# A change to a kernel

A Trainium2 kernel in Tile. Each change is traced through the code before it is run; then its result is given, and at the end why.

## The inputs

From the reference program:

~~~python
D_MODEL = 2048
BATCH = 1
SEQ = 256
DEPTH = 1
HEAD_DIM = 64
ATTN_HEADS = D_MODEL // 128
KV_HEADS = ATTN_HEADS // 4
Q_DIM = ATTN_HEADS * HEAD_DIM
KV_DIM = KV_HEADS * HEAD_DIM
WINDOW = 128
ATTN_BLOCK = 128
ROPE_THETA = 10000.0
D_INNER = D_MODEL
SSM_HEAD_DIM = 64
SSM_HEADS = D_INNER // SSM_HEAD_DIM
SSM_GROUPS = 4
D_STATE = 128
CONV_WIDTH = 4
CHUNK = 128
CONV_DIM = D_INNER + 2 * SSM_GROUPS * D_STATE
FFN_HIDDEN = -(-(8 * D_MODEL) // (3 * 256)) * 256
PLE_DIM = 256
IN_DIM = Q_DIM + 2 * KV_DIM + D_INNER + CONV_DIM + SSM_HEADS + 2 * D_MODEL
NORM_EPS = 1e-6
SSM_NORM_EPS = 1e-5
kernel_name = "hybrid_swa_sink_ssd_gated_block"
_drawn_inputs = setup_inputs
def setup_inputs(seed: int = 0) -> dict:
    key = jax.random.key(seed)
    ks = jax.random.split(key, 24)
    L = DEPTH
    ones_noise = lambda k, shape: 1.0 + 0.05 * jax.random.normal(k, shape, jnp.float32)
    dt0 = jnp.exp(jax.random.uniform(ks[5], (L, SSM_HEADS), jnp.float32, np.log(1e-3), np.log(1e-1)))
    return {
        "x": jax.random.normal(ks[0], (BATCH, SEQ, D_MODEL), jnp.float32),
        "p": jax.random.normal(ks[1], (DEPTH, BATCH, SEQ, PLE_DIM), jnp.float32),
        "positions": jnp.tile(jnp.arange(SEQ, dtype=jnp.int32)[None], (BATCH, 1)),
        "g_mix": ones_noise(ks[2], (L, D_MODEL)),
        "w_in": _dense(ks[3], (L, D_MODEL, IN_DIM), D_MODEL),
        "conv_w": _dense(ks[4], (L, CONV_WIDTH, CONV_DIM), CONV_WIDTH),
        "conv_b": 0.02 * jax.random.normal(ks[6], (L, CONV_DIM), jnp.float32),
        "dt_bias": dt0 + jnp.log(-jnp.expm1(-dt0)),
        "a_log": jnp.log(jax.random.uniform(ks[7], (L, SSM_HEADS), jnp.float32, 1.0, 16.0)),
        "d_skip": ones_noise(ks[8], (L, SSM_HEADS)),
        "g_ssd": ones_noise(ks[9], (L, D_INNER)),
        "sinks": 0.5 * jax.random.normal(ks[10], (L, ATTN_HEADS), jnp.float32),
        "w_attn_br": _dense(ks[11], (L, Q_DIM, D_MODEL), Q_DIM),
        "w_ssd_br": _dense(ks[12], (L, D_INNER, D_MODEL), D_INNER),
        "w_o": _dense(ks[13], (L, D_MODEL, D_MODEL), D_MODEL),
        "g_ffn": ones_noise(ks[14], (L, D_MODEL)),
        "w_gate": _dense(ks[15], (L, D_MODEL, FFN_HIDDEN), D_MODEL),
        "w_up": _dense(ks[16], (L, D_MODEL, FFN_HIDDEN), D_MODEL),
        "w_down": _dense(ks[17], (L, FFN_HIDDEN, D_MODEL), FFN_HIDDEN),
        "g_ple": ones_noise(ks[18], (L, D_MODEL)),
        "w_ple_gate": _dense(ks[19], (L, D_MODEL, D_MODEL), D_MODEL),
        "w_ple_proj": _dense(ks[20], (L, PLE_DIM, D_MODEL), PLE_DIM),
        "g_final": ones_noise(ks[21], (D_MODEL,)),
    }
def setup_inputs(seed=0):
    import zlib
    import numpy as np
    out = dict(_drawn_inputs(seed))
    spreads = {}
    factors = {'conv_b': 3.901, 'd_skip': 3.717, 'sinks': 8.0, 'g_ple': 7.485}
    for name, (base, spread) in spreads.items():
        noise = np.random.default_rng([zlib.crc32(name.encode()), seed]).standard_normal(out[name].shape)
        drawn = base * np.exp(spread * noise) if base else spread * noise
        out[name] = __import__('jax').numpy.asarray(drawn.astype(out[name].dtype))
    for name, factor in factors.items():
        out[name] = (out[name] * factor).astype(out[name].dtype)
    return out
~~~

## The kernel

This version passes the check below.

~~~python
from collections import deque
from contextlib import ExitStack
import numpy as np
import concourse.bass as bass
import concourse.tile as tile
from concourse import mybir
from concourse._compat import with_exitstack
from concourse.masks import make_identity
F32 = mybir.dt.float32
F32R = mybir.dt.float32r
I32 = mybir.dt.int32
AF = mybir.ActivationFunctionType
ALU = mybir.AluOpType
AX = mybir.AxisListType
P = 128
D = 2048
SEQ = 256
NT = SEQ // P
KD = D // P
NB = 512
HD = 64
NH = 16
NKV = 4
SSM_H = 32
GROUPS = 4
HPG = SSM_H // GROUPS
FFN = 5632
PLE = 256
QO, KO, ZO, XO, BO, CO, DTO, GAO, GSO = 0, 1024, 1536, 3584, 5632, 6144, 6656, 6688, 8736
V_GMIX, V_GSSD, V_GFFN, V_GPLE, V_CW, V_CB = 0, 16, 32, 48, 64, 160
NVEC = 184
R_DTB, R_ALOG, R_DSK, R_SINK = 0, 32, 64, 96
NROW = 112
WARM = 7
EPS = 1e-6
SSM_EPS = 1e-5
NEG = -1.0e30
ROPE_THETA = 10000.0
RND = 12582912.0
RND_MID = RND * 2.0 ** 9
RND_HIGH = RND * 2.0 ** 18
def _two_pi_parts():
    parts, rest = [], 2.0 * np.pi
    for _ in range(3):
        e = np.floor(np.log2(rest))
        q = 2.0 ** (e - 11)
        c = np.floor(rest / q) * q
        parts.append(float(c))
        rest -= c
    parts.append(float(np.float32(rest)))
    return parts
@with_exitstack
def block_kernel(ctx: ExitStack, tc: tile.TileContext, x, x_t, p_t, positions, vecs, rows, g_final,
                 w_in, w_attn_br, w_ssd_br, w_o, w_gate, w_up, w_down, w_ple_gate,
                 w_ple_proj, out):
    nc = tc.nc
    const = ctx.enter_context(tc.tile_pool(name="const", bufs=1))
    big_p = ctx.enter_context(tc.tile_pool(name="big", bufs=17))
    wraw_p = ctx.enter_context(tc.tile_pool(name="wraw", bufs=4))
    whi_p = ctx.enter_context(tc.tile_pool(name="whi", bufs=4))
    wlo_p = ctx.enter_context(tc.tile_pool(name="wlo", bufs=3))
    roll_p = ctx.enter_context(tc.tile_pool(name="roll", bufs=5))
    stat_p = ctx.enter_context(tc.tile_pool(name="stat", bufs=4))
    acc_p = ctx.enter_context(tc.tile_pool(name="acc", bufs=4, space=bass.MemoryType.PSUM))
    aux_p = ctx.enter_context(tc.tile_pool(name="aux", bufs=4, space=bass.MemoryType.PSUM))
    def big(shape, dtype=F32, name="big"):
        return big_p.tile(shape, dtype, name=name, tag="big")
    def roll(name="roll"):
        return roll_p.tile([P, NB], F32, name=name, tag="roll")
    def acc_tile():
        return acc_p.tile([P, NB], F32, name="acc", tag="acc")
    def aux_tile():
        return aux_p.tile([P, NB], F32, name="aux", tag="aux")
    side, heads = deque(), deque()
    def pump(n):
        for _ in range(n):
            for q in (side, heads):
                if q:
                    q.popleft()()
    def drain(*queues):
        for q in queues or (side,):
            while q:
                q.popleft()()
    def idle():
        pass
    ident = const.tile([P, P], F32, name="ident")
    make_identity(nc, ident)
    vec = const.tile([P, NVEC], F32, name="vec")
    row = const.tile([P, NROW], F32, name="row")
    def vcol(base, i):
        return vec[:, base + i:base + i + 1]
    def bcast_mid(ap, n):
        a, b = ap.shape
        return ap.unsqueeze(1).broadcast_to([a, n, b])
    def bcast_last(ap, n):
        a, b = ap.shape
        return ap.unsqueeze(2).broadcast_to([a, b, n])
    def split_to(dst, j0, ps, gains=None):
        if gains is None:
            nc.scalar.copy(out=dst[:, 0, j0:j0 + 2, :], in_=ps)
            nc.vector.tensor_tensor(out=dst[:, 1, j0:j0 + 2, :], in0=ps,
                                    in1=dst[:, 0, j0:j0 + 2, :].bitcast(F32), op=ALU.subtract)
        else:
            for j in range(2):
                nc.scalar.activation(out=dst[:, 0, j0 + j, :], in_=ps[:, j, :], func=AF.Copy,
                                     scale=gains[j])
                nc.vector.scalar_tensor_tensor(out=dst[:, 1, j0 + j, :], in0=ps[:, j, :],
                                               scalar=gains[j],
                                               in1=dst[:, 0, j0 + j, :].bitcast(F32),
                                               op0=ALU.mult, op1=ALU.subtract)
    def transpose_pair(src, col0, dst, j0, gains=None):
        ps = aux_tile().rearrange("p (j t) -> p j t", j=2)
        for j in range(2):
            for t in range(NT):
                c = col0 + j * P
                nc.tensor.transpose(out=ps[:, j, t * P:(t + 1) * P], in_=src[t][:, c:c + P],
                                    identity=ident)
        split_to(dst, j0, ps, gains)
    def feat_tiles(n, name):
        return [big([P, 2, 4, SEQ], F32R, name=name) for _ in range(n)]
    def stat(tiles, k):
        return tiles[k // 4][:, 0, k % 4, :], tiles[k // 4][:, 1, k % 4, :]
    def mean_parts(n, eps, name):
        m = const.tile([P, NT, n + 1], F32, name=name)
        nc.vector.memset(m[:, :, n:n + 1], eps)
        return m
    mhalf = const.tile([P, NT], F32, name="mhalf")
    nc.gpsimd.memset(mhalf, -0.5)
    def rsqrt_mean(parts, out_r):
        n = out_r.shape[1]
        s = stat_p.tile([P, NT], F32, name="rms_s")[:, :n]
        nc.vector.tensor_reduce(out=s, in_=parts, op=ALU.add, axis=AX.X)
        nc.gpsimd.tensor_tensor(out=out_r, in0=s, in1=mhalf[:, :n], op=ALU.pow)
    def nblock(w, col0, lhs, nk, subs=((0, NB),), pumps=1, before=None, kc=2):
        width = sum(s[1] for s in subs)
        accs = [[acc_tile() for _ in range(NT)] for _ in subs]
        for c in range(nk // kc):
            if before is not None:
                before(c)
            wr = wraw_p.tile([P, kc, width], F32, name="wr", tag="wr")
            nc.sync.dma_start(
                out=wr, in_=w[c * kc * P:(c + 1) * kc * P, col0:col0 + width].rearrange(
                    "(k p) n -> p k n", p=P))
            wh = whi_p.tile([P, kc, width], F32R, name="wh", tag="wh")
            nc.scalar.copy(out=wh, in_=wr)
            wl = wlo_p.tile([P, kc, width], F32R, name="wl", tag="wl")
            nc.vector.tensor_tensor(out=wl, in0=wr, in1=wh.bitcast(F32), op=ALU.subtract)
            for kk in range(kc):
                k = kc * c + kk
                hi, lo = lhs(k)
                for si, (s0, sn) in enumerate(subs):
                    for t in range(NT):
                        o = accs[si][t][:, :sn]
                        ts = slice(t * P, (t + 1) * P)
                        cs = slice(s0, s0 + sn)
                        nc.tensor.matmul(o, hi[:, ts], wh[:, kk, cs], start=(k == 0), stop=False)
                        nc.tensor.matmul(o, hi[:, ts], wl[:, kk, cs], start=False, stop=False)
                        nc.tensor.matmul(o, lo[:, ts], wh[:, kk, cs], start=False,
                                         stop=(k == nk - 1))
            pump(pumps)
        return accs
    warm = roll("warm")
    nc.vector.memset(warm, 0.0)
    wps = aux_tile()
    for _ in range(WARM):
        nc.tensor.matmul(wps[:, 0:P], warm[:, 0:P], warm[:, P:2 * P], start=True, stop=True)
    nc.scalar.dma_start(out=vec, in_=vecs)
    warm_act = stat_p.tile([P, 2], F32, name="warm_act")
    nc.gpsimd.memset(warm_act, 0.0)
    nc.scalar.copy(out=warm_act, in_=warm_act)
    xT = [big([P, 8, SEQ], F32, name="xT") for _ in range(2)]
    sq = big([P, 2, 2, SEQ], F32, name="sq")
    ones = const.tile([P, 2], F32, name="ones")
    nc.vector.memset(ones, 1.0)
    pos_i = const.tile([P, NT], I32, name="pos_i")
    upper = const.tile([P, P], F32, name="upper")
    nc.gpsimd.memset(upper, 1.0)
    nc.gpsimd.affine_select(out=upper, in_=upper, compare_op=ALU.is_ge, fill=0.0, base=0,
                            pattern=[[1, P]], channel_multiplier=-1)
    below = const.tile([P, P], F32, name="below")
    nc.gpsimd.memset(below, 1.0)
    nc.gpsimd.affine_select(out=below, in_=below, compare_op=ALU.is_ge, fill=0.0, base=-1,
                            pattern=[[-1, P]], channel_multiplier=1)
    below_r = const.tile([P, P], F32R, name="below_r")
    nc.vector.tensor_copy(out=below_r, in_=below)
    amask = const.tile([P, 2 * P], F32, name="amask")
    nc.gpsimd.memset(amask, 0.0)
    nc.gpsimd.affine_select(out=amask, in_=amask, compare_op=ALU.is_ge, fill=NEG, base=-1,
                            pattern=[[1, 2 * P]], channel_multiplier=-1)
    nc.gpsimd.affine_select(out=amask, in_=amask, compare_op=ALU.is_ge, fill=NEG, base=P,
                            pattern=[[-1, 2 * P]], channel_multiplier=1)
    invf = const.tile([P, HD // 2], F32, name="invf")
    for i in range(HD // 2):
        f = float(np.float32(ROPE_THETA) ** np.float32(-i * 2.0 / HD))
        nc.gpsimd.memset(invf[:, i:i + 1], f)
    uT = feat_tiles(4, "uT")
    r1 = const.tile([P, NT], F32, name="r1")
    ssq1 = mean_parts(1, EPS, "ssq1")
    def fetch_x(i):
        ks = slice(2 * i % 8, 2 * i % 8 + 2)
        nc.sync.dma_start(out=xT[i // 4][:, ks, :], in_=x_t[:, 2 * i:2 * i + 2, :])
    def load_u(k):
        ks = slice(k % 8 & ~1, (k % 8 & ~1) + 2)
        xk = xT[k // 8][:, ks, :]
        if k % 2 == 0:
            fetch_x(k // 2)
            split_to(uT[k // 4], k % 4, xk, [vcol(V_GMIX, k), vcol(V_GMIX, k + 1)])
            return
        if k == 13:
            nc.gpsimd.dma_start(out=row, in_=rows.partition_broadcast(P))
            nc.gpsimd.dma_start(out=pos_i, in_=positions)
        nc.scalar.activation(out=sq[:, min(k // 2, 1)], in_=xk, func=AF.Square, scale=D ** -0.5)
        if k > 1:
            nc.gpsimd.tensor_tensor(out=sq[:, 0], in0=sq[:, 0], in1=sq[:, 1], op=ALU.add)
        if k == KD - 1:
            nc.gpsimd.tensor_tensor(out=sq[:, 0, 0], in0=sq[:, 0, 0], in1=sq[:, 0, 1], op=ALU.add)
            token_sums()
    def token_sums():
        ps = aux_tile()
        for t in range(NT):
            nc.tensor.matmul(ps[:, 2 * t:2 * t + 2], sq[:, 0, 0, t * P:(t + 1) * P], ones,
                             start=True, stop=True)
        nc.vector.tensor_copy(out=ssq1[:, :, 0:1], in_=ps[:, 0:4].rearrange("p (t a) -> p t a", t=NT)[:, :, 0:1])
        rsqrt_mean(ssq1, r1)
    def lhs_u(k):
        return stat(uT, k)
    def evac_rows(ps, width, col0, dst, r):
        for t in range(NT):
            nc.scalar.activation(out=dst[t][:, col0:col0 + width], in_=ps[t][:, :width],
                                 func=AF.Copy, scale=r[:, t:t + 1])
    def conv_pair(src, col0, ctile, acc):
        ps = aux_tile().rearrange("p (j t) -> p j t", j=2)
        for j in range(2):
            for t in range(NT):
                c = col0 + j * P
                nc.tensor.transpose(out=ps[:, j, t * P:(t + 1) * P], in_=src[t][:, c:c + P],
                                    identity=ident)
        for j in range(2):
            def tap(i):
                return vcol(V_CW, i * 24 + ctile + j)
            nc.scalar.activation(out=acc[:, j, :], in_=ps[:, j, :], func=AF.Identity,
                                 scale=tap(3), bias=vcol(V_CB, ctile + j))
            for sh in (1, 2, 3):
                nc.vector.scalar_tensor_tensor(out=acc[:, j, sh:], in0=ps[:, j, :SEQ - sh],
                                               scalar=tap(3 - sh), in1=acc[:, j, sh:],
                                               op0=ALU.mult, op1=ALU.add)
    bcT = big([P, 2, GROUPS, SEQ], F32, name="bcT")
    bc_acc = {}
    brow = const.tile([P, GROUPS, P], F32, name="brow")
    def queue_bc(which, src, nt0=0):
        def pair(i):
            def run():
                if i == 0:
                    bc_acc[which] = big([P, 4, SEQ], F32, name="cacc")
                a = bc_acc[which]
                conv_pair(src, i * 2 * P, 16 + 4 * which + 2 * i, a[:, 2 * i:2 * i + 2, :])
                if i == 1:
                    nc.scalar.activation(out=bcT[:, which], in_=a, func=AF.Silu)
            return run
        side.extend((pair(0), idle, pair(1)) + (idle,) * 8)
        if which == 0:
            def tr():
                ps = aux_tile().rearrange("p (g n) -> p g n", g=GROUPS)
                for g in range(GROUPS):
                    nc.tensor.transpose(out=ps[:, g, :], in_=bcT[:, 0, g, 0:P], identity=ident)
                nc.scalar.copy(out=brow, in_=ps)
            side.append(tr)
    accs = nblock(w_in, BO, lhs_u, KD, pumps=0, before=load_u, kc=1)
    xb = [roll("xb") for _ in range(NT)]
    evac_rows(accs[0], NB, 0, xb, r1)
    queue_bc(0, xb)
    rot = const.tile([P, NT, 2, HD // 2], F32, name="rot")
    def make_rot():
        pos_f = stat_p.tile([P, NT], F32, name="pos_f")
        nc.vector.tensor_copy(out=pos_f, in_=pos_i)
        ang = stat_p.tile([P, NT, HD // 2], F32, name="ang")
        nc.vector.tensor_tensor(out=ang, in0=bcast_last(pos_f, HD // 2),
                                in1=bcast_mid(invf, NT), op=ALU.mult)
        k = stat_p.tile([P, NT, HD // 2], F32, name="rot_k")
        kh = stat_p.tile([P, NT, HD // 2], F32, name="rot_kh")
        km = stat_p.tile([P, NT, HD // 2], F32, name="rot_km")
        inv2pi = 1.0 / (2.0 * np.pi)
        c1, c2, c3, c4 = _two_pi_parts()
        def rnd(o, i, m):
            nc.vector.tensor_scalar(out=o, in0=i, scalar1=m, scalar2=None, op0=ALU.add)
            nc.vector.tensor_scalar(out=o, in0=o, scalar1=-m, scalar2=None, op0=ALU.add)
        def less(kk, c):
            nc.vector.scalar_tensor_tensor(out=ang, in0=kk, scalar=-c, in1=ang, op0=ALU.mult,
                                           op1=ALU.add)
        nc.vector.tensor_scalar(out=k, in0=ang, scalar1=inv2pi, scalar2=None, op0=ALU.mult)
        rnd(k, k, RND)
        rnd(kh, k, RND_HIGH)
        nc.vector.tensor_tensor(out=k, in0=k, in1=kh, op=ALU.subtract)
        rnd(km, k, RND_MID)
        nc.vector.tensor_tensor(out=k, in0=k, in1=km, op=ALU.subtract)
        for kk, c in ((kh, c1), (km, c1), (kh, c2), (k, c1), (km, c2), (kh, c3), (k, c2),
                      (km, c3), (kh, c4), (k, c3), (km, c4), (k, c4)):
            less(kk, c)
        nc.vector.tensor_scalar(out=k, in0=ang, scalar1=inv2pi, scalar2=None, op0=ALU.mult)
        rnd(k, k, RND)
        for c in (c1, c2, c3, c4):
            less(k, c)
        nc.vector.tensor_scalar(out=kh, in0=ang, scalar1=float(np.pi / 2), scalar2=None,
                                op0=ALU.add)
        nc.vector.tensor_scalar(out=km, in0=kh, scalar1=float(np.pi), scalar2=-2.0 * np.pi,
                                op0=ALU.is_gt, op1=ALU.mult)
        nc.vector.tensor_tensor(out=kh, in0=kh, in1=km, op=ALU.add)
        lim = 3.1415925
        for a, o in ((kh, 0), (ang, 1)):
            nc.vector.tensor_scalar(out=a, in0=a, scalar1=lim, scalar2=-lim, op0=ALU.min,
                                    op1=ALU.max)
            nc.scalar.activation(out=rot[:, :, o, :], in_=a, func=AF.Sin)
        for t in range(NT):
            nc.vector.tensor_scalar(out=rot[:, t], in0=rot[:, t], scalar1=r1[:, t:t + 1],
                                    scalar2=None, op0=ALU.mult)
    side.append(make_rot)
    W2 = (NB + SSM_H) // 2
    accs = nblock(w_in, CO, lhs_u, KD, subs=((0, W2), (W2, W2)), kc=1)
    cb = [roll("cb") for _ in range(NT)]
    dtv = const.tile([P, NT, SSM_H], F32, name="dtv")
    for t in range(NT):
        nc.vector.scalar_tensor_tensor(out=dtv[:, t], in0=accs[1][t][:, W2 - SSM_H:W2],
                                       scalar=r1[:, t:t + 1],
                                       in1=row[:, R_DTB:R_DTB + SSM_H],
                                       op0=ALU.mult, op1=ALU.add)
    evac_rows(accs[0], W2, 0, cb, r1)
    for t in range(NT):
        nc.vector.tensor_scalar(out=cb[t][:, W2:], in0=accs[1][t][:, :NB - W2],
                                scalar1=r1[:, t:t + 1], scalar2=None, op0=ALU.mult)
    dt = const.tile([P, NT, SSM_H], F32, name="dt")
    av = const.tile([P, NT, SSM_H], F32, name="av")
    ahi = const.tile([P, NT, SSM_H], F32R, name="ahi")
    alo = const.tile([P, NT, SSM_H], F32R, name="alo")
    dstate = const.tile([P, SSM_H], F32, name="dstate")
    eacs = const.tile([P, SSM_H], F32, name="eacs")
    def make_dt():
        def t3(name):
            return stat_p.tile([P, NT, SSM_H], F32, name=name, tag="dtmp")
        e = t3("dt_e")
        nc.vector.tensor_scalar(out=e, in0=dtv, scalar1=-1.0, scalar2=None, op0=ALU.mult)
        nc.vector.tensor_tensor(out=e, in0=e, in1=dtv, op=ALU.min)
        nc.scalar.activation(out=e, in_=e, func=AF.Exp)
        s = t3("dt_s")
        nc.vector.tensor_scalar(out=s, in0=e, scalar1=2.0, scalar2=None, op0=ALU.add)
        nc.vector.reciprocal(out=s, in_=s)
        nc.vector.tensor_tensor(out=s, in0=s, in1=e, op=ALU.mult)
        s2 = t3("dt_s2")
        nc.vector.tensor_tensor(out=s2, in0=s, in1=s, op=ALU.mult)
        nc.vector.tensor_scalar(out=e, in0=s2, scalar1=1.0 / 17.0, scalar2=None, op0=ALU.mult)
        for n in (15, 13, 11, 9, 7, 5, 3):
            nc.vector.scalar_tensor_tensor(out=e, in0=e, scalar=1.0 / n, in1=s2, op0=ALU.add,
                                           op1=ALU.mult)
        nc.vector.scalar_tensor_tensor(out=e, in0=e, scalar=1.0, in1=s, op0=ALU.add,
                                       op1=ALU.mult)
        nc.vector.tensor_scalar(out=s, in0=dtv, scalar1=0.0, scalar2=None, op0=ALU.max)
        nc.vector.scalar_tensor_tensor(out=dt, in0=e, scalar=2.0, in1=s, op0=ALU.mult,
                                       op1=ALU.add)
        ea = stat_p.tile([P, SSM_H], F32, name="ea")
        nc.scalar.activation(out=ea, in_=row[:, R_ALOG:R_ALOG + SSM_H], func=AF.Exp)
        nc.vector.scalar_tensor_tensor(out=av, in0=dt, scalar=-1.0, in1=bcast_mid(ea, NT),
                                       op0=ALU.mult, op1=ALU.mult)
        nc.vector.tensor_copy(out=ahi, in_=av)
        nc.vector.tensor_tensor(out=alo, in0=av, in1=ahi.bitcast(F32), op=ALU.subtract)
    def make_decays():
        ps = aux_tile()
        nc.tensor.matmul(ps[:, 0:SSM_H], below, av[:, 0, :], start=True, stop=True)
        nc.tensor.matmul(ps[:, SSM_H:2 * SSM_H], upper, av[:, 1, :], start=True, stop=True)
        nc.scalar.activation(out=dstate, in_=ps[:, 0:SSM_H], func=AF.Exp)
        nc.scalar.activation(out=eacs, in_=ps[:, SSM_H:2 * SSM_H], func=AF.Exp)
    side.extend((make_dt, idle, idle, idle, make_decays))
    queue_bc(1, cb)
    yT = feat_tiles(4, "yT")
    ssq2 = mean_parts(GROUPS, SSM_EPS, "ssq2")
    GW = HPG * HD
    mix = {}
    def hslice(g):
        return slice(g * HPG, (g + 1) * HPG)
    def queue_decay(g):
        builds, products = [], []
        for c in range(NT):
            def build(c=c):
                rr = big([P, 2, HPG, P], F32R, name="dec_in")
                mix[g, c, "rr"] = rr
                for i, a in ((0, ahi), (1, alo)):
                    nc.gpsimd.tensor_tensor(out=rr[:, i], in0=bcast_mid(upper, HPG),
                                            in1=bcast_last(a[:, c, hslice(g)].bitcast(F32), P),
                                            op=ALU.mult)
            def mats(c=c):
                rr = mix.pop((g, c, "rr"))
                if c == 0:
                    mix[g, "m"] = big([P, NT, HPG, P], F32, name="dec")
                m = mix[g, "m"]
                for h in range(2):
                    ps = aux_tile()
                    hs = slice(h * 4, h * 4 + 4)
                    for i in range(2):
                        nc.tensor.matmul(ps, below_r, rr[:, i, hs, :], start=(i == 0),
                                         stop=(i == 1))
                    nc.scalar.activation(out=m[:, c, hs, :], in_=ps, func=AF.Exp)
                cs = slice(c * P, (c + 1) * P)
                ps = aux_tile()
                nc.tensor.matmul(ps[:, :P], bcT[:, 0, g, cs], bcT[:, 1, g, cs], start=True,
                                 stop=True)
                cbm = stat_p.tile([P, P], F32, name="cbm")
                nc.vector.tensor_tensor(out=cbm, in0=ps[:, :P], in1=upper, op=ALU.mult)
                nc.gpsimd.tensor_tensor(out=m[:, c], in0=m[:, c], in1=bcast_mid(cbm, HPG),
                                        op=ALU.mult)
            builds.append(build)
            products.append(mats)
        side.extend((builds[0], idle, builds[1], idle, products[0], idle, products[1]))
    def queue_xs(g, src):
        def conv(i):
            def run():
                if i == 0:
                    mix[g, "xc"] = big([P, 4, SEQ], F32, name="xc")
                xc = mix[g, "xc"]
                conv_pair(src, i * 2 * P, 4 * g + 2 * i, xc[:, 2 * i:2 * i + 2, :])
                if i == 1:
                    nc.scalar.activation(out=xc, in_=xc, func=AF.Silu)
            return run
        def rows_of(t):
            def run():
                xc = mix[g, "xc"]
                if t == 0:
                    mix[g, "xd"] = big([P, NT, 2, GW], F32, name="xd")
                xd = mix[g, "xd"]
                ps = aux_tile()
                for i in range(4):
                    nc.tensor.transpose(out=ps[:, i * P:(i + 1) * P],
                                        in_=xc[:, i, t * P:(t + 1) * P], identity=ident)
                psh = ps.rearrange("p (e d) -> p e d", e=HPG)
                for i, s in ((0, dt[:, t, hslice(g)]),
                             (1, row[:, R_DSK + g * HPG:R_DSK + (g + 1) * HPG])):
                    nc.vector.tensor_tensor(
                        out=xd[:, t, i].rearrange("p (e d) -> p e d", e=HPG), in0=psh,
                        in1=bcast_last(s, HD), op=ALU.mult)
                if t == 0:
                    xs = mix[g, "sz"][:, 2]
                    nc.gpsimd.tensor_tensor(
                        out=xs.rearrange("p (e d) -> p e d", e=HPG),
                        in0=xd[:, 0, 0].rearrange("p (e d) -> p e d", e=HPG),
                        in1=bcast_last(dstate[:, hslice(g)], HD), op=ALU.mult)
            return run
        def states():
            ps = aux_tile()
            nc.tensor.matmul(ps, brow[:, g, :], mix[g, "sz"][:, 2], start=True, stop=True)
            nc.scalar.copy(out=mix[g, "sz"][:, 3], in_=ps)
        def diag(t):
            def run():
                xd, m = mix[g, "xd"], mix[g, "m"]
                ps = aux_tile()
                for e in range(HPG):
                    es = slice(e * HD, (e + 1) * HD)
                    nc.tensor.matmul(ps[:, es], m[:, t, e, :], xd[:, t, 0, es], start=True,
                                     stop=True)
                nc.vector.tensor_tensor(out=xd[:, t, 1], in0=ps, in1=xd[:, t, 1], op=ALU.add)
                if t == 1:
                    po = aux_tile()
                    nc.tensor.matmul(po, bcT[:, 1, g, P:SEQ], mix[g, "sz"][:, 3], start=True,
                                     stop=True)
                    nc.vector.tensor_tensor(
                        out=xd[:, 1, 0].rearrange("p (e d) -> p e d", e=HPG),
                        in0=po.rearrange("p (e d) -> p e d", e=HPG),
                        in1=bcast_last(eacs[:, hslice(g)], HD), op=ALU.mult)
                    nc.gpsimd.tensor_tensor(out=xd[:, 1, 1], in0=xd[:, 1, 1], in1=xd[:, 1, 0],
                                            op=ALU.add)
            return run
        def gate():
            xd, sz = mix[g, "xd"], mix.pop((g, "sz"))
            for t in range(NT):
                nc.gpsimd.tensor_tensor(out=xd[:, t, 1], in0=xd[:, t, 1], in1=sz[:, t],
                                        op=ALU.mult)
                junk = roll("junk")
                nc.scalar.activation(out=junk, in_=xd[:, t, 1], func=AF.Square, scale=D ** -0.5,
                                     accum_out=ssq2[:, t, g:g + 1])
        def flip(i):
            def run():
                xd = mix[g, "xd"]
                transpose_pair([xd[:, t, 1] for t in range(NT)], i * 2 * P, yT[g], 2 * i,
                               [vcol(V_GSSD, 4 * g + 2 * i + j) for j in range(2)])
            return run
        side.extend((conv(0), conv(1), idle, idle, rows_of(0), rows_of(1), idle, states, diag(0),
                     diag(1), gate, idle, flip(0), flip(1)))
    qrot = big([P, NT, NH, HD], F32, name="qrot")
    kk = big([P, 2, NKV * SEQ], F32, name="kk")
    krot = kk[:, 0, :NT * NKV * HD].rearrange("p (t h d) -> p t h d", t=NT, h=NKV)
    kT = kk[:, 1].rearrange("p (h k) -> p h k", h=NKV)
    vz = [big([P, NT, NKV, 2, 2, HD], F32R, name="vz") for _ in range(2)]
    for v in vz:
        nc.gpsimd.memset(v.bitcast(F32), 0.0)
    def rope(ps, t, dst):
        pv = ps.rearrange("p (h a d) -> p h a d", h=4, a=2)
        cosb = rot[:, t, 0].unsqueeze(1).unsqueeze(1).broadcast_to([P, 4, 2, HD // 2])
        sinb = bcast_mid(rot[:, t, 1], 4)
        dv = dst.rearrange("p h (a d) -> p h a d", a=2)
        tmp = roll("rtmp")[:, :4 * HD].rearrange("p (h a d) -> p h a d", h=4, a=2)
        nc.vector.tensor_tensor(out=dv, in0=pv, in1=cosb, op=ALU.mult)
        nc.vector.tensor_tensor(out=tmp[:, :, 0], in0=pv[:, :, 1], in1=sinb, op=ALU.mult)
        nc.vector.tensor_tensor(out=tmp[:, :, 1], in0=pv[:, :, 0], in1=sinb, op=ALU.mult)
        nc.gpsimd.tensor_tensor(out=dv[:, :, 0], in0=dv[:, :, 0], in1=tmp[:, :, 0],
                                op=ALU.subtract)
        nc.gpsimd.tensor_tensor(out=dv[:, :, 1], in0=dv[:, :, 1], in1=tmp[:, :, 1], op=ALU.add)
    accs = nblock(w_in, KO, lhs_u, KD)
    for t in range(NT):
        rope(accs[0][t][:, 0:256], t, krot[:, t])
        vf = roll("vf")[:, :256]
        nc.scalar.activation(out=vf, in_=accs[0][t][:, 256:512], func=AF.Copy,
                             scale=r1[:, t:t + 1])
        vf = vf.rearrange("p (h d) -> p h d", h=NKV)
        for a in range(2):
            hi, lo = vz[0][:, t, :, a, a], vz[1][:, t, :, a, a]
            nc.vector.tensor_copy(out=hi, in_=vf)
            nc.gpsimd.tensor_tensor(out=lo, in0=vf, in1=hi.bitcast(F32), op=ALU.subtract)
    for j in range(2):
        accs = nblock(w_in, QO + j * NB, lhs_u, KD)
        for t in range(NT):
            for i in range(2):
                rope(accs[0][t][:, i * 256:(i + 1) * 256], t,
                     qrot[:, t, 8 * j + i:8 * j + 8:2, :])
    qT = big([P, 8, SEQ], F32, name="qT")
    attnT = feat_tiles(2, "attnT")
    def q_flip(i):
        def run():
            ps = aux_tile().rearrange("p (j t) -> p j t", j=2)
            for j in range(2):
                pi = 2 * i + j
                for t in range(NT):
                    nc.tensor.transpose(out=ps[:, j, t * P:(t + 1) * P],
                                        in_=qrot[:, t, 2 * pi:2 * pi + 2, :].rearrange(
                                            "p h d -> p (h d)"), identity=ident)
            nc.scalar.copy(out=qT[:, 2 * i:2 * i + 2, :], in_=ps)
        return run
    def k_flip():
        ps = aux_tile().rearrange("p (j t) -> p j t", j=2)
        for j in range(2):
            for t in range(NT):
                nc.tensor.transpose(out=ps[:, j, t * P:(t + 1) * P],
                                    in_=krot[:, t, 2 * j:2 * j + 2, :].rearrange(
                                        "p h d -> p (h d)"), identity=ident)
        nc.gpsimd.memset(kT, 0.0)
        for j in range(2):
            nc.scalar.copy(out=kT[0:HD, 2 * j, :], in_=ps[0:HD, j, :])
            nc.scalar.copy(out=kT[HD:P, 2 * j + 1, :], in_=ps[HD:P, j, :])
    def queue_heads(g):
        def scores():
            s = big([P, 4, 3 * P], F32, name="sc")
            mix["s", g] = s
            mx = stat_p.tile([P, NT, 4], F32, name="mx")
            mix["mx", g] = mx
            ps = aux_tile().rearrange("p (h k) -> p h k", h=4)
            for h in range(4):
                pi = (g // 2) * 4 + h
                nc.tensor.matmul(ps[:, h, :], qT[:, pi, 0:P], kT[:, g, 0:P], start=True,
                                 stop=True)
            nc.vector.scalar_tensor_tensor(out=s[:, :, 0:P], in0=ps, scalar=HD ** -0.5,
                                           in1=bcast_mid(amask[:, P:], 4), op0=ALU.mult,
                                           op1=ALU.add)
            for i in range(2):
                ps = aux_tile().rearrange("p (h k) -> p h k", h=2)
                for h in range(2):
                    pi = (g // 2) * 4 + 2 * i + h
                    nc.tensor.matmul(ps[:, h, :], qT[:, pi, P:SEQ], kT[:, g, :], start=True,
                                     stop=True)
                nc.vector.scalar_tensor_tensor(out=s[:, 2 * i:2 * i + 2, P:], in0=ps,
                                               scalar=HD ** -0.5, in1=bcast_mid(amask, 2),
                                               op0=ALU.mult, op1=ALU.add)
            nc.vector.tensor_reduce(out=mx[:, 0], in_=s[:, :, 0:P], op=ALU.max, axis=AX.X)
            nc.vector.tensor_reduce(out=mx[:, 1], in_=s[:, :, P:], op=ALU.max, axis=AX.X)
        def soft():
            s, mx = mix["s", g], mix.pop(("mx", g))
            sink = bcast_mid(row[:, R_SINK + 4 * g:R_SINK + 4 * g + 4], NT)
            nc.vector.tensor_tensor(out=mx, in0=mx, in1=sink, op=ALU.max)
            es = stat_p.tile([P, NT, 4], F32, name="es")
            nc.vector.tensor_tensor(out=es, in0=sink, in1=mx, op=ALU.subtract)
            nc.vector.tensor_scalar(out=mx, in0=mx, scalar1=-1.0, scalar2=None, op0=ALU.mult)
            den = stat_p.tile([P, NT, 4], F32, name="den")
            for t, ks in ((0, slice(0, P)), (1, slice(P, 3 * P))):
                for h in range(4):
                    nc.scalar.activation(out=s[:, h, ks], in_=s[:, h, ks], func=AF.Exp,
                                         bias=mx[:, t, h:h + 1],
                                         accum_out=den[:, t, h:h + 1])
            nc.scalar.activation(out=es, in_=es, func=AF.Exp)
            nc.vector.tensor_tensor(out=den, in0=den, in1=es, op=ALU.add)
            nc.vector.reciprocal(out=den, in_=den)
            for t, ks in ((0, slice(0, P)), (1, slice(P, 3 * P))):
                nc.gpsimd.tensor_tensor(out=s[:, :, ks], in0=s[:, :, ks],
                                        in1=bcast_last(den[:, t], ks.stop - ks.start),
                                        op=ALU.mult)
        def p_flip():
            s = mix.pop(("s", g))
            pt = [big([P, 2, 2, 3 * P], F32R, name="pt") for _ in range(2)]
            mix["pt", g] = pt
            for a in range(2):
                for b in range(3):
                    ps = aux_tile()[:, :2 * P].rearrange("p (i k) -> p i k", i=2)
                    for i in range(2):
                        nc.tensor.transpose(out=ps[:, i, :],
                                            in_=s[:, 2 * i + a, b * P:(b + 1) * P],
                                            identity=ident)
                    bs = slice(b * P, (b + 1) * P)
                    nc.scalar.copy(out=pt[0][:, a, :, bs], in_=ps)
                    nc.vector.tensor_tensor(out=pt[1][:, a, :, bs], in0=ps,
                                            in1=pt[0][:, a, :, bs].bitcast(F32),
                                            op=ALU.subtract)
        def values():
            pt = mix.pop(("pt", g))
            ps = aux_tile().rearrange("p (i t) -> p i t", i=2)
            for kt, cs, qs in ((0, slice(0, 2 * P), slice(0, SEQ)),
                               (1, slice(2 * P, 3 * P), slice(P, SEQ))):
                for a in range(2):
                    for vi, pi in ((0, 0), (1, 0), (0, 1)):
                        nc.tensor.matmul(
                            ps[:, :, qs], vz[vi][:, kt, g, a].rearrange("p b d -> p (b d)"),
                            pt[pi][:, a, :, cs], start=(kt == 0 and a == 0 and vi + pi == 0),
                            stop=(kt == 1 and a == 1 and pi == 1))
            split_to(attnT[g // 2], 2 * (g % 2), ps)
        return scores, soft, p_flip, values
    heads.append(k_flip)
    for i in range(4):
        heads.append(q_flip(i))
    for g in (0, 2):
        for f0, f1 in zip(queue_heads(g), queue_heads(g + 1)):
            heads.extend((f0, f1, idle))
    for g in range(GROUPS):
        accs = nblock(w_in, ZO + g * NB, lhs_u, KD)
        sz = big([P, 4, NB], F32, name="sz")
        for t in range(NT):
            nc.scalar.activation(out=sz[:, t], in_=accs[0][t], func=AF.Silu, scale=r1[:, t:t + 1])
        mix[g, "sz"] = sz
        queue_decay(g)
        accs = nblock(w_in, XO + g * NB, lhs_u, KD)
        xs = [roll("xs") for _ in range(NT)]
        evac_rows(accs[0], NB, 0, xs, r1)
        queue_xs(g, xs)
    merged = [big([P, D], F32, name="merged") for _ in range(NT)]
    mergedT = None
    def cols(j):
        return slice(j * NB, (j + 1) * NB)
    for j in range(4):
        accs = nblock(w_in, GAO + j * NB, lhs_u, KD)
        for t in range(NT):
            nc.scalar.activation(out=merged[t][:, cols(j)], in_=accs[0][t], func=AF.Sigmoid,
                                 scale=r1[:, t:t + 1])
    drain(heads)
    r2 = const.tile([P, NT], F32, name="r2")
    for j in range(4):
        accs = nblock(w_attn_br, j * NB, lambda k: stat(attnT, k), 8)
        for t in range(NT):
            nc.vector.tensor_tensor(out=merged[t][:, cols(j)], in0=accs[0][t],
                                    in1=merged[t][:, cols(j)], op=ALU.mult)
    drain()
    rsqrt_mean(ssq2, r2)
    mergedT = feat_tiles(4, "mergedT")
    def queue_flip(src, dst, j, gbase=None):
        for i in range(2):
            def run(i=i):
                gains = None
                if gbase is not None:
                    gains = [vcol(gbase, 4 * j + 2 * i + jj) for jj in range(2)]
                transpose_pair(src, j * NB + i * 2 * P, dst[j], 2 * i, gains)
            side.append(run)
    for j in range(4):
        accs = nblock(w_in, GSO + j * NB, lhs_u, KD)
        gs = [roll("gs") for _ in range(NT)]
        for t in range(NT):
            nc.scalar.activation(out=gs[t], in_=accs[0][t], func=AF.Sigmoid,
                                 scale=r1[:, t:t + 1])
        accs = nblock(w_ssd_br, j * NB, lambda k: stat(yT, k), KD)
        for t in range(NT):
            nc.vector.scalar_tensor_tensor(out=gs[t], in0=accs[0][t], scalar=r2[:, t:t + 1],
                                           in1=gs[t], op0=ALU.mult, op1=ALU.mult)
            nc.vector.tensor_tensor(out=merged[t][:, cols(j)], in0=merged[t][:, cols(j)],
                                    in1=gs[t], op=ALU.add)
        queue_flip(merged, mergedT, j)
    drain()
    h = [big([P, D], F32, name="h") for _ in range(NT)]
    for t in range(NT):
        nc.gpsimd.dma_start(out=h[t], in_=x[t * P:(t + 1) * P, :])
    hT = feat_tiles(4, "hT")
    def square_sum(j, ssq):
        for t in range(NT):
            junk = roll("junk")
            nc.scalar.activation(out=junk, in_=h[t][:, cols(j)], func=AF.Square, scale=D ** -0.5,
                                 accum_out=ssq[:, t, j:j + 1])
    ssq3 = mean_parts(4, EPS, "ssq3")
    for j in range(4):
        accs = nblock(w_o, j * NB, lambda k: stat(mergedT, k), KD)
        for t in range(NT):
            nc.vector.tensor_tensor(out=h[t][:, cols(j)], in0=accs[0][t], in1=h[t][:, cols(j)],
                                    op=ALU.add)
        queue_flip(h, hT, j, V_GFFN)
        side.append(lambda j=j: square_sum(j, ssq3))
    drain()
    r3 = const.tile([P, NT], F32, name="r3")
    rsqrt_mean(ssq3, r3)
    def hidden(j, dst):
        accs = nblock(w_gate, j * NB, lambda k: stat(hT, k), KD)
        act = [roll("act") for _ in range(NT)]
        for t in range(NT):
            nc.scalar.activation(out=act[t], in_=accs[0][t], func=AF.Silu,
                                 scale=r3[:, t:t + 1])
        accs = nblock(w_up, j * NB, lambda k: stat(hT, k), KD)
        for t in range(NT):
            nc.vector.scalar_tensor_tensor(out=act[t], in0=accs[0][t], scalar=r3[:, t:t + 1],
                                           in1=act[t], op0=ALU.mult, op1=ALU.mult)
        for i in range(2):
            side.append(lambda i=i: transpose_pair(act, i * 2 * P, dst, 2 * i))
    ssq4 = mean_parts(4, EPS, "ssq4")
    h2T = pT = gfin = None
    halves = ((0, 6), (6, FFN // NB))
    for j0, j1 in halves:
        last = j1 == FFN // NB
        actT = []
        for j in range(j0, j1):
            actT.append(big([P, 2, 4, SEQ], F32R, name="actT"))
            hidden(j, actT[-1])
        drain()
        if last:
            h2T = feat_tiles(4, "h2T")
            pT = [big([P, 2, 2, SEQ], F32R, name="pT")]
            pt = roll("pt").rearrange("p (j t) -> p j t", j=2)
            nc.gpsimd.dma_start(out=pt, in_=p_t)
            split_to(pT[0], 0, pt)
            gfin = big([P, D], F32, name="gfin")
            nc.gpsimd.dma_start(out=gfin, in_=g_final.partition_broadcast(P))
        for j in range(4):
            accs = nblock(w_down[j0 * NB:j1 * NB], j * NB, lambda k, a=actT: stat(a, k),
                          4 * (j1 - j0))
            for t in range(NT):
                nc.vector.tensor_tensor(out=h[t][:, cols(j)], in0=accs[0][t],
                                        in1=h[t][:, cols(j)], op=ALU.add)
            if last:
                queue_flip(h, h2T, j, V_GPLE)
                side.append(lambda j=j: square_sum(j, ssq4))
    drain()
    r4 = const.tile([P, NT], F32, name="r4")
    rsqrt_mean(ssq4, r4)
    ssq5 = mean_parts(5, EPS, "ssq5")
    r5 = const.tile([P, NT], F32, name="r5")
    last_h = [big([P, 4, NB], F32R, name="last_h") for _ in range(4)]
    last_l = [big([P, 4, NB], F32R, name="last_l") for _ in range(4)]
    def load_last(c):
        wr = wraw_p.tile([P, 2, NB], F32, name="wr", tag="wr")
        nc.sync.dma_start(out=wr, in_=w_ple_gate[c * 2 * P:(c + 1) * 2 * P, 3 * NB:].rearrange(
            "(k p) n -> p k n", p=P))
        ks = slice(2 * (c % 2), 2 * (c % 2) + 2)
        nc.scalar.copy(out=last_h[c // 2][:, ks], in_=wr)
        nc.vector.tensor_tensor(out=last_l[c // 2][:, ks], in0=wr,
                                in1=last_h[c // 2][:, ks].bitcast(F32), op=ALU.subtract)
    def mix_in(t, ps, pp, c0, n):
        gt = roll("gt")[:, :n]
        hc = h[t][:, c0:c0 + n]
        nc.scalar.activation(out=gt, in_=ps, func=AF.Sigmoid, scale=r4[:, t:t + 1])
        nc.vector.tensor_tensor(out=gt, in0=gt, in1=pp, op=ALU.mult)
        nc.vector.tensor_tensor(out=hc, in0=hc, in1=gt, op=ALU.add)
    def norm_in(t, c0, n, i, ssq):
        junk = roll("junk")[:, :n]
        hc = h[t][:, c0:c0 + n]
        nc.scalar.activation(out=junk, in_=hc, func=AF.Square, scale=D ** -0.5,
                             accum_out=ssq[:, t, i:i + 1])
        nc.vector.tensor_tensor(out=hc, in0=hc, in1=gfin[:, c0:c0 + n], op=ALU.mult)
    def finish(t):
        rsqrt_mean(ssq5[:, t:t + 1], r5[:, t:t + 1])
        ts = slice(t * P, (t + 1) * P)
        for i in range(4):
            hc = h[t][:, cols(i)]
            if i % 2 == 0:
                nc.vector.tensor_scalar(out=hc, in0=hc, scalar1=r5[:, t:t + 1], scalar2=None,
                                        op0=ALU.mult)
                nc.sync.dma_start(out=out[ts, cols(i)], in_=hc)
            else:
                nc.scalar.activation(out=hc, in_=hc, func=AF.Copy, scale=r5[:, t:t + 1])
                nc.scalar.dma_start(out=out[ts, cols(i)], in_=hc)
    steps = deque(range(8))
    def run_ahead(c):
        if c % 2 and steps:
            load_last(steps.popleft())
    def projected(j):
        accs = nblock(w_ple_proj, j * NB, lambda k: stat(pT, k), PLE // P)
        pp = [roll("pp") for _ in range(NT)]
        for t in range(NT):
            nc.vector.tensor_copy(out=pp[t], in_=accs[0][t])
        return pp
    nc.vector.memset(ssq5[:, :, 4:5], 0.0)
    for j in range(3):
        pp = projected(j)
        accs = nblock(w_ple_gate, j * NB, lambda k: stat(h2T, k), KD,
                      before=run_ahead if j else None)
        for t in range(NT):
            mix_in(t, accs[0][t], pp[t], j * NB, NB)
            norm_in(t, j * NB, NB, j, ssq5)
    pp = projected(3)
    for t in range(NT):
        ts = slice(t * P, (t + 1) * P)
        for i, (s0, sn) in enumerate(((0, NB),) if t == 0 else ((0, NB // 2), (NB // 2, NB // 2))):
            o = acc_tile()[:, :sn]
            for k in range(KD):
                hi, lo = stat(h2T, k)
                wh, wl = last_h[k // 4][:, k % 4], last_l[k // 4][:, k % 4]
                cs = slice(s0, s0 + sn)
                nc.tensor.matmul(o, hi[:, ts], wh[:, cs], start=(k == 0), stop=False)
                nc.tensor.matmul(o, hi[:, ts], wl[:, cs], start=False, stop=False)
                nc.tensor.matmul(o, lo[:, ts], wh[:, cs], start=False, stop=(k == KD - 1))
            mix_in(t, o, pp[t][:, cs], 3 * NB + s0, sn)
            norm_in(t, 3 * NB + s0, sn, 3 + i, ssq5)
        finish(t)
_OUTS = [((1, SEQ, D), "float32")]
def _layout(inputs):
    def a(name):
        return np.ascontiguousarray(inputs[name])
    def by_partition(v):
        return v.reshape(-1, P).T
    def features_on_partitions(v):
        return np.ascontiguousarray(v.reshape(SEQ, -1, P).transpose(2, 1, 0))
    vecs = np.concatenate(
        [by_partition(a(n)) for n in ("g_mix", "g_ssd", "g_ffn", "g_ple", "conv_w", "conv_b")],
        axis=1)
    rows = np.concatenate([a(n).reshape(-1) for n in ("dt_bias", "a_log", "d_skip", "sinks")])
    return {
        "x": a("x").reshape(SEQ, D),
        "x_t": features_on_partitions(a("x").reshape(SEQ, D)),
        "p_t": features_on_partitions(a("p").reshape(SEQ, PLE)),
        "positions": np.ascontiguousarray(a("positions").reshape(NT, P).T),
        "vecs": np.ascontiguousarray(vecs),
        "rows": rows,
        "g_final": a("g_final"),
        "w_in": a("w_in")[0],
        "w_attn_br": a("w_attn_br")[0],
        "w_ssd_br": a("w_ssd_br")[0],
        "w_o": a("w_o")[0],
        "w_gate": a("w_gate")[0],
        "w_up": a("w_up")[0],
        "w_down": a("w_down")[0],
        "w_ple_gate": a("w_ple_gate")[0],
        "w_ple_proj": a("w_ple_proj")[0],
    }
def kernel(**inputs):
    import concourse.bacc as _bacc
    from concourse.bass_utils import run_bass_kernel_spmd as _run
    nc = _bacc.Bacc("TRN2", target_bir_lowering=False, num_devices=1)
    arrays, args = {}, []
    for name, arr in _layout(inputs).items():
        arrays[f"in_{name}_dram"] = arr
        args.append(nc.dram_tensor(f"in_{name}_dram", arr.shape, mybir.dt.from_np(arr.dtype),
                                   kind="ExternalInput").ap())
    for i, (shape, dtype) in enumerate(_OUTS):
        args.append(nc.dram_tensor(f"out_{i}_dram", (SEQ, D), mybir.dt.from_np(np.dtype(dtype)),
                                   kind="ExternalOutput").ap())
    with tile.TileContext(nc) as tc:
        block_kernel(tc, *args)
    r = _run(nc, [arrays], core_ids=[0])
    return r.results[0]["out_0_dram"].reshape(_OUTS[0][0])
~~~

## The check

Each version is built for the chip and then run in the instruction-level simulator with its race detector on. The run must end, and the outputs must be finite and agree with the reference within bounds. A version can fail by a data race, a semaphore race, a deadlock, NaN or inf, wrong values, a read of memory that it has not written, or a refusal by the build. The simulator fills memory that was never written with NaN and refuses most reads of bytes that still belong to an earlier tile. Tile gives a tile its slot at its first write; tiles of one tag take their slots in the order in which the code first writes them, while other ready work may be reordered; a deadlock over slots is found when the kernel is built. The race detector takes semaphore waits and drains, with what follows from them, as order. Queue order serves between TensorE's matmuls and transposes, except in the row-tile case below; on another engine it does not order a compute instruction's write after an earlier compute instruction's read, whatever the distance. It also counts as data races, when nothing orders them, two engines on one PSUM bank and 32-partition quadrant, reads included; two matmuls from different row tiles of one tiling mode into one bank and quadrant; and two Pool instructions in which different Q7 cores both read or both write the same 16 partitions, the cores being counted from each operand's start partition. A wait on an engine's compute instruction covers its earlier compute instructions. Most reads of SBUF or PSUM bytes last written under another tensor's name are refused, padding included.

## Change 1, to the kernel above

~~~diff
--- before.py
+++ after.py
@@ -55,11 +55,11 @@
                  w_ple_proj, out):
     nc = tc.nc
     const = ctx.enter_context(tc.tile_pool(name="const", bufs=1))
-    big_p = ctx.enter_context(tc.tile_pool(name="big", bufs=17))
-    wraw_p = ctx.enter_context(tc.tile_pool(name="wraw", bufs=4))
+    big_p = ctx.enter_context(tc.tile_pool(name="big", bufs=15))
+    wraw_p = ctx.enter_context(tc.tile_pool(name="wraw", bufs=5))
     whi_p = ctx.enter_context(tc.tile_pool(name="whi", bufs=4))
-    wlo_p = ctx.enter_context(tc.tile_pool(name="wlo", bufs=3))
-    roll_p = ctx.enter_context(tc.tile_pool(name="roll", bufs=5))
+    wlo_p = ctx.enter_context(tc.tile_pool(name="wlo", bufs=4))
+    roll_p = ctx.enter_context(tc.tile_pool(name="roll", bufs=8))
     stat_p = ctx.enter_context(tc.tile_pool(name="stat", bufs=4))
     acc_p = ctx.enter_context(tc.tile_pool(name="acc", bufs=4, space=bass.MemoryType.PSUM))
     aux_p = ctx.enter_context(tc.tile_pool(name="aux", bufs=4, space=bass.MemoryType.PSUM))
~~~

### Trace

1. The diff, hunk by hunk.
 - `big_p` bufs 17→15: SBUF tag "big", used by every large tile.
 - `wraw_p` 4→5: tag "wr".
 - `wlo_p` 3→4: tag "wl".
 - `roll_p` 5→8: tag "roll".
 - No shape, index, PSUM pool or instruction changes.

2. Does it fit? The largest "big" tile is `[P, 2, 4, SEQ]` at 4 bytes, 8 KiB; wr, wh and wl are at most 2·512·4 = 4 KiB; roll is 2 KiB.
 - Before: 136 + 16 + 16 + 12 + 10 = 190 KiB.
 - After: 120 + 20 + 16 + 16 + 16 = 188 KiB.
 - The total shrinks by 2 KiB, so space closes.

3. Do the deeper wr, wl and roll rings upset anything? Each tile is requested afresh by `wraw_p.tile`, `wlo_p.tile` or `roll(...)` and written whole over the range read: `dma_start(out=wr...)`, `tensor_tensor(out=wl...)`. More slots only relax waits. Closed.

4. Can 15 big slots hold the tail? At step 6 of `load_last`, h 2, h2T 4, gfin 1, pT 1, last_h 4 and last_l 4 make 16.
 - pT's last read is in `projected(3)`, whose matmuls need neither last_l[3] nor its successors.
 - Two wr slots are held by load_last(6) and load_last(7), and three remain for the other chunks.
 - The acc slots of `projected(2)` are freed by its `tensor_copy`.
 - pT can therefore leave first, making exactly 15. This place is tight but not a proven cycle.

5. The FFN and merge phases.
 - First FFN half: h 2, hT 4, actT 6 = 12.
 - Last half, after hT: h 2, actT 5, h2T 4, pT, gfin = 13.
 - The GSO loop: uT 4, yT 4, merged 2, mergedT 4 = 14.
 - All fit in 15.

6. The attention and SSD interleave, where `pump(1)` pops one side and one head item per chunk, 8 per `nblock` with kc=2. Before the `for g in range(GROUPS)` loop:
 - The CO block has 16 pumps and empties 13 side items. KO and QO0 empty the next 16 (`make_dt`, 3 idle, `make_decays`, pair, idle, pair, 8 idle).
 - xT, sq and both cacc tiles are dead. Live are uT 4, bcT 1, vz 2, qrot 1, kk 1 = 9.
 - Heads, numbered: 0 k_flip, 1-4 q_flip, 5-6 scores, 7 idle, 8-9 soft, 10 idle, 11-12 p_flip, 13 idle, 14-15 values.

7. Block Z of g=0, pumps 0-7, side empty. q_flip creates qT and finishes qrot; scores creates sc0 and sc1. Live: uT 4, bcT 1, vz 2, kk 1, qT 1, sc 2 = 11. Then `sz` makes 12, and `queue_decay(0)` queues build0, idle, build1, idle, products0, idle, products1.

8. Block X of g=0, pumps 8-11, side before heads.
 - Pump 8: build0 writes dec_in (13), then soft0.
 - Pump 9: idle, soft1.
 - Pump 10: build1 writes the second dec_in (14), then idle.
 - Pump 11: idle, then p_flip(0), which writes `pt[0]` (15) and `pt[1]` (16).
 - With 15 slots, the first write of `pt[1]` must wait for a release.

9. Can any of the 15 be released earlier by reordering?
 - sc0: its last reader is the sixth transpose of p_flip(0). Each of six (a, b) trips takes an `aux_tile()`; there are 4 aux slots. Each is freed only after the subtract that writes `pt[1]`, so the fifth trip never gets a slot and sc0 stays.
 - Both dec_in tiles: read by `mats`, whose `aux_tile()` comes after p_flip(0)'s in tag order, so it is held behind the fifth.
 - sc1: p_flip(1), the same aux queue.
 - qT and kk: scores of g=2 and 3, later aux tiles. vz and pt[0]: `values`, which also needs pt[1].
 - bcT: `mats` and `diag`, later aux. sz: `states` and `gate`, behind later aux.
 - uT 4: the remaining `w_in` blocks up to GSO. Their `lhs_u` matmuls reach later accs, and the GSO block of the code stands behind merged tiles written under tag "big" (`sigmoid` into merged), themselves later first writes. So uT stays.
 - Every holder waits directly or indirectly on pt[1].

10. A cross-check of the count against 17. At pump 12 products0 writes `dec` and finishes one dec_in. p_flip(1) then stands on uT 4, bcT, vz 2, kk, qT, sc1, sz, dec_in, dec, pt 2 = 15, and its own two pt tiles make 17. That equals the old bufs exactly, so the old value had no slack and the count agrees with the passing code.

11. Weighing. Space and the enlarged rings are sound, and the tail is tight but releasable. The first fault met, on every schedule, is at p_flip(0) during block X of g=0: sixteen big tiles needed at once with fifteen slots, in a closed cycle through the aux slots. The forecast is a slot deadlock found when the kernel is built.

Verdict before the run: it deadlocks (chance of passing: 3 in 100).

### Result

The version deadlocked.

~~~text
DeadlockException: Deadlock detected!
Tile aux_1759 (needed by I-1760, InstMatmult from kernel.py::597) is waiting for a slot of tag 'aux' (without tag= or offset=, a tile's tag is its name) of pool 'aux' (bufs=4); all of that tag's slots are held by aux_1739, aux_1744, aux_1749, aux_1754.
Tile pt_1738 (needed by I-1743, InstTensorTensor from kernel.py::602) is waiting for a slot of tag 'big' of pool 'big' (bufs=15); all of that tag's slots are held by bcT_167, dec_in_1641, dec_in_1716, kk_825, pt_1737, qT_1399, sc_1546, sc_1582, sz_1618, uT_160, uT_161, uT_162, uT_163, vz_826, vz_827.
Tile acc_2497 (needed by I-2505, InstMatmult from kernel.py::156) is waiting for a slot of tag 'acc' (without tag= or offset=, a tile's tag is its name) of pool 'acc' (bufs=4); all of that tag's slots are held by acc_1934, acc_1935, acc_2234, acc_2235.
Tile wh_2590 (needed by I-2591, InstTensorCopy from kernel.py::145) is waiting for a slot of tag 'wh' (without tag= or offset=, a tile's tag is its name) of pool 'whi' (bufs=4); all of that tag's slots are held by wh_2501, wh_2522, wh_2540, wh_2572.
Tile wr_2724 (needed by I-2725, InstDMACopy from kernel.py::141) is waiting for a slot of tag 'wr' (without tag= or offset=, a tile's tag is its name) of pool 'wraw' (bufs=5); all of that tag's slots are held by wr_2588, wr_2619, wr_2651, wr_2683, wr_2706.
If the tiles on a line above must be live at the same time, raise bufs= for their tag or give some of them another tag.
  line 849, in kernel: with tile.TileContext(nc) as tc:
~~~

## Trying a fix

Steps 8 and 9 found this fault. pt_1738 is `pt[1]` of p_flip(0), facing fifteen held big slots. aux_1759 is the fifth trip's tile, and aux_1739, aux_1744, aux_1749 and aux_1754 wait for subtracts into pt_1738. The acc, wh and wr lines follow.

~~~diff
--- before.py
+++ after.py
@@ -408,10 +408,11 @@
             builds.append(build)
             products.append(mats)
-        side.extend((builds[0], idle, builds[1], idle, products[0], idle, products[1]))
+        side.extend((builds[0], idle, products[0], idle, builds[1], idle, products[1]))
     def queue_xs(g, src):
         def conv(i):
             def run():
                 if i == 0:
-                    mix[g, "xc"] = big([P, 4, SEQ], F32, name="xc")
+                    mix[g, "xc"] = mix[g, "sz"][:, 2:4].rearrange(
+                        "p a t -> p (a t)").rearrange("p (i t) -> p i t", i=4)
                 xc = mix[g, "xc"]
                 conv_pair(src, i * 2 * P, 4 * g + 2 * i, xc[:, 2 * i:2 * i + 2, :])
@@ -435,5 +436,5 @@
                         out=xd[:, t, i].rearrange("p (e d) -> p e d", e=HPG), in0=psh,
                         in1=bcast_last(s, HD), op=ALU.mult)
-                if t == 0:
+                if t == 1:
                     xs = mix[g, "sz"][:, 2]
                     nc.gpsimd.tensor_tensor(
@@ -619,7 +620,10 @@
     for i in range(4):
         heads.append(q_flip(i))
-    for g in (0, 2):
-        for f0, f1 in zip(queue_heads(g), queue_heads(g + 1)):
-            heads.extend((f0, f1, idle))
+    for g in range(2):
+        f = queue_heads(g)
+        heads.extend((f[0], idle, f[1], idle, f[2], idle, f[3]))
+    f, f1 = queue_heads(2), queue_heads(3)
+    heads.extend((f[0], f1[0], idle, f[1], f1[1], idle, idle, f[2], idle, f[3], f1[2], idle,
+                  f1[3]))
     for g in range(GROUPS):
         accs = nblock(w_in, ZO + g * NB, lhs_u, KD)
@@ -785,4 +789,6 @@
     for j in range(3):
         pp = projected(j)
+        if j == 2:
+            pp_last = projected(3)
         accs = nblock(w_ple_gate, j * NB, lambda k: stat(h2T, k), KD,
                       before=run_ahead if j else None)
@@ -790,5 +796,5 @@
             mix_in(t, accs[0][t], pp[t], j * NB, NB)
             norm_in(t, j * NB, NB, j, ssq5)
-    pp = projected(3)
+    pp = pp_last
     for t in range(NT):
         ts = slice(t * P, (t + 1) * P)
~~~

In code order the big count now peaks at 15: pumps 9 and 11 need 14, pumps 16, 20, 26, 28 and 29 need 15, and so does `queue_decay(3)` beside merged and attnT. The tail also needs 15, because pT ends before `last_h[2]`. Roll holds four pp tiles plus gt and junk within 8. Space stays at 188 KiB. The main risks are a miscounted lifetime, with no spare slot, and the xc view inside sz. Chance of passing: 86 in 100.

The patched version passed the check.

The run confirms that the patched version passes with every count of change 1 kept; it was not run on a chip. The patch cures the fault and gives up the paired heads of groups 0 and 1 and `xc`'s own slot. "pumps 9 and 11 need 14": pump 11 needs 13. "pumps 16, 20, 26, 28 and 29 need 15": 26, 28 and 29 need 14. No hunk was tested alone.

## Why change 1 failed

The deciding rule, stated in the check, is that a tile takes its slot at its first write and that tiles of one tag are first written in code order. A wait therefore never ends when each holder's last reader stands behind the waiting write, here through the aux slots. Before the change 17 big slots covered both `p_flip` calls. The raised wraw, wlo and roll counts are not what the cycle rests on.

On a chip. The build stops while the instructions are being ordered, so no program exists and nothing reaches a chip.

The trace in hindsight. Steps 8 and 9 decided it, and the cycle they trace holds: sixteen tiles for fifteen slots at the first `p_flip`, closed through four aux slots. One detail of step 9 is wrong: each of the six trips has two transposes, so the last reader of sc0 is the twelfth transpose, in the sixth trip, and it is blocked all the same. The result settles them. The tail of step 4 lies after the deadlock, and its order in the failing version, with pT still to be read while the last big tiles are written, was never reached. The patched version moves `projected(3)` ahead of it, so its pass does not test that step. That 16 slots would also fail without a reordering, as step 10's count suggests, is not run.

To carry over. When a change lowers `bufs` of a tag shared by many long-lived tiles, count the live tiles at each first write in pump order, and check whether every holder's last reader stands behind the waiting write, directly or through a slot of another tag, here aux, that only this write can free; one holder that can still finish is enough to end the wait.
